# A change to a kernel

A Trainium2 kernel in raw Bass. Each change is traced through the code before it is run; then its result is given, and at the end why.

## The inputs

From the reference program:

~~~python
D_MODEL = 1024
BATCH = 1
SEQ = 512
DEPTH = 1
DEC_BATCH = 8
DEC_SEQ = 16
PAST_LEN = 128
CHUNK = 64
Q_BLOCK = 128
N_MIXERS = 2
SB_HEADS = 16
SB_HEAD_DIM = D_MODEL // SB_HEADS
RW_HEAD_DIM = 64
RW_HEADS = D_MODEL // RW_HEAD_DIM
DECAY_LORA = 64
AAA_LORA = 64
GATE_LORA = 160
N_EXPERTS = 16
N_GROUPS = 4
EXPERTS_PER_GROUP = N_EXPERTS // N_GROUPS
TOP_K = 2
D_EXPERT = 512
NORM_EPS = 1e-6
LNX_EPS = 64e-5
kernel_name = 'hybrid_stickbreak_rwkv7_grouped_moe_stream_step'
_drawn_inputs = setup_inputs
def setup_inputs(seed: int = 0) -> dict:
    key = jax.random.key(seed)
    ks = iter(jax.random.split(key, 48))
    f32 = jnp.float32
    nrm = lambda shape, scale: jax.random.normal(next(ks), shape, f32) * scale
    D = D_MODEL
    return {
        'x_prompt': nrm((BATCH, SEQ, D), 1.0),
        'x_sample': nrm((DEC_BATCH, DEC_SEQ, D), 1.0),
        'cache_sb_k': nrm((DEC_BATCH, PAST_LEN, SB_HEADS, SB_HEAD_DIM), 1.0),
        'cache_sb_v': nrm((DEC_BATCH, PAST_LEN, SB_HEADS, SB_HEAD_DIM), 1.0),
        'state_rw_wkv': nrm((DEC_BATCH, RW_HEADS, RW_HEAD_DIM, RW_HEAD_DIM), 0.5),
        'state_rw_shift': nrm((DEC_BATCH, 1, D), 1.0),
        'c_prompt': nrm((BATCH, D), 1.0),
        'c_sample': nrm((DEC_BATCH, D), 1.0),
        'ada_w': nrm((DEPTH, D, 6 * D), 0.5 * D ** -0.5),
        'ada_b': nrm((DEPTH, 6 * D), 0.02),
        'norm_mix_g': 1.0 + nrm((DEPTH, D), 0.02),
        'norm_ffn_g': 1.0 + nrm((DEPTH, D), 0.02),
        'final_norm_g': 1.0 + nrm((D,), 0.02),
        'sb_w_qkv': nrm((D, 3 * D), D ** -0.5),
        'sb_w_o': nrm((D, D), D ** -0.5),
        'rw_mu': jax.random.uniform(next(ks), (6, D), f32, 0.0, 1.0),
        'rw_w_r': nrm((D, D), D ** -0.5),
        'rw_w_k': nrm((D, D), D ** -0.5),
        'rw_w_v': nrm((D, D), D ** -0.5),
        'rw_w0': jax.random.uniform(next(ks), (D,), f32, -5.0, 0.0),
        'rw_w1': nrm((D, DECAY_LORA), D ** -0.5),
        'rw_w2': nrm((DECAY_LORA, D), 0.5 * DECAY_LORA ** -0.5),
        'rw_a0': nrm((D,), 0.3),
        'rw_a1': nrm((D, AAA_LORA), D ** -0.5),
        'rw_a2': nrm((AAA_LORA, D), 0.5 * AAA_LORA ** -0.5),
        'rw_g1': nrm((D, GATE_LORA), D ** -0.5),
        'rw_g2': nrm((GATE_LORA, D), GATE_LORA ** -0.5),
        'rw_k_k': 0.85 + nrm((D,), 0.02),
        'rw_k_a': 1.0 + nrm((D,), 0.02),
        'rw_r_k': nrm((RW_HEADS, RW_HEAD_DIM), 0.1),
        'rw_lnx_g': 1.0 + nrm((D,), 0.02),
        'rw_lnx_b': nrm((D,), 0.02),
        'rw_w_o': nrm((D, D), D ** -0.5),
        'router_w': nrm((D, N_EXPERTS), D ** -0.5),
        'router_bias': nrm((N_EXPERTS,), 0.01),
        'exp_w_gate': nrm((DEPTH, N_EXPERTS, D, D_EXPERT), D ** -0.5),
        'exp_w_up': nrm((DEPTH, N_EXPERTS, D, D_EXPERT), D ** -0.5),
        'exp_w_down': nrm((DEPTH, N_EXPERTS, D_EXPERT, D), D_EXPERT ** -0.5),
    }
def setup_inputs(seed=0):
    import zlib
    import numpy as np
    out = dict(_drawn_inputs(seed))
    spreads = {}
    factors = {'norm_mix_g': 3.01, 'final_norm_g': 2.883}
    for name, (base, spread) in spreads.items():
        noise = np.random.default_rng([zlib.crc32(name.encode()), seed]).standard_normal(out[name].shape)
        drawn = base * np.exp(spread * noise) if base else spread * noise
        out[name] = __import__('jax').numpy.asarray(drawn.astype(out[name].dtype))
    for name, factor in factors.items():
        out[name] = (out[name] * factor).astype(out[name].dtype)
    return out
~~~

## The kernel

This version passes the check below. Parts that the changes do not touch are left out, as marked.

~~~python
from contextlib import ExitStack
import concourse.bass as bass
from concourse import mybir
F32 = mybir.dt.float32
I32 = mybir.dt.int32
BF16 = mybir.dt.bfloat16
F32R = mybir.dt.float32r
ALU = mybir.AluOpType
ACT = mybir.ActivationFunctionType
AX_X = mybir.AxisListType.X
P = 128
D = 1024
KD = D // P
SEQ = 512
NS = 8
SS = 16
NSAM = NS * SS
PAST = 128
TOK = SEQ + NSAM
NT = TOK // P
NTP = SEQ // P
NC = 1 + NS
H = 16
HD = 64
NPAIR = H // 2
CW = 32
NG4 = P // CW
ADW = 512
BIAS_ROW = CW - 1
NE = 16
NGRP = 4
EPG = NE // NGRP
FE = 512
KF = FE // P
EPS = 1e-6
SCALE = HD ** -0.5
def stream_step(nc, io):
    with ExitStack() as ctx:
        build(nc, io, ctx)
def build(nc, io, ctx):
    def sb(name, shape, dt=F32, c=ctx):
        return c.enter_context(nc.sbuf_tensor(name, shape, dt))
    def next_place():
        return -(-nc.sbuf_base // 32) * 32
    def sem(name):
        return ctx.enter_context(nc.semaphore(name))
# ... lines 47 to 99 left out
    ZC = 6 * 512
    ZH = ZC // 2
    SELF = 2048 + 256
    PAST_AT = SELF + P
# ... lines 104 to 122 left out
    MAX_SLOTS = NE + 2 * TOK // P - 1
    exp_w = sb("exp_w", [P, 2, 3 * 4096])
# ... lines 125 to 156 left out
    TAB_E, TAB_N = 0, MAX_SLOTS + 1
    TAB_F = TAB_N + 1
    TAB_G = TAB_F + MAX_SLOTS + 1
    TAB_W = TAB_G + MAX_SLOTS + 1
    TAB_L = TAB_W + MAX_SLOTS + 1
    TAB = TAB_L + 1
# ... lines 163 to 174 left out
    phase_r.close()
    x_slot = sb("x_slot", [P, D])
    y_slot = sb("y_slot", [P, D])
    sig = sb("sig", [P, FE])
    hid = sb("hid", [P, FE])
    hidT = sb("hidT", [P, KF, P])
    last_pick_T = sb("last_pick_T", [P, NT * P])
    sb("h2_tok_end", [P, NT * D - 2 * D - 2 * FE - KF * P - NT * P])
    x_slotT_hi = sb("x_slotT_hi", [P, KD, P], F32R)
    x_slotT_lo = sb("x_slotT_lo", [P, KD, P], F32R)
    RING = 4
    UK = KD // RING
    KS = 3
    WUNITS = 2 * RING + KS
    w_lo = sb("w_lo", [P, RING, UK * FE], F32R)
    last_pick = nc.alloc_sbuf_tensor_at("last_pick", [P, NT, P], F32, offset=sq_tmp_at, align_bytes=32)
    first_pick = nc.alloc_sbuf_tensor_at("first_pick", [P, NT, P], F32, offset=tmp_at, align_bytes=32)
    lane = nc.alloc_sbuf_tensor_at("lane", [P, P], I32, offset=tmp_at + 4 * NT * P, align_bytes=32)
    lane_f = nc.alloc_sbuf_tensor_at("lane_f", [P, P], F32, offset=tmp_at + 4 * (NT + 1) * P, align_bytes=32)
    y_last = x_slot
    x_first = sq_tmp
    fetch_i = nc.alloc_sbuf_tensor_at("fetch_i", [P, NT, 2], I32, offset=over_at, align_bytes=32)
    small = cmp4[:, :, :, :].rearrange("p a b c -> p (a b c)")
    limit = small[:, 0:3]
    within = small[:, 8:8 + 2 * NT].rearrange("p (t r) -> p t r", r=2)
# ... lines 200 to 203 left out
    first_at = moved
    w_hi = nc.alloc_sbuf_tensor_at("w_hi", [P, RING, UK * FE], F32R, offset=h_T_at, align_bytes=32)
    early_y = exp_w[:, 0, 0:NT * D].rearrange("p (t n) -> p t n", n=D)
    late_y = exp_w[:, 0, NT * D:2 * NT * D].rearrange("p (t n) -> p t n", n=D)
    g_fin = exp_w[:, 0, 2 * NT * D:2 * NT * D + D]
    TILES = (NT - 1,) + tuple(range(NT - 1))
    g_ffn = tmp
    hidT_hi = nc.alloc_sbuf_tensor_at("hidT_hi", [P, KS, P], F32R, offset=tmp_at, align_bytes=32)
    hidT_lo = nc.alloc_sbuf_tensor_at("hidT_lo", [P, KS, P], F32R, offset=tmp_at + 4 * KS * P, align_bytes=32)
    ZIN = -(-(MAX_SLOTS + 1) // (NPAIR - 1))
    ZOUT = -(-(MAX_SLOTS - NE - 1) // (NPAIR - 1))
    slots_in = nc.dram_tensor("slots_in", [ZIN * (NPAIR - 1) * P, D], F32, kind="Internal").ap()
    slots_out = nc.dram_tensor("slots_out", [(NE + 1 + ZOUT * (NPAIR - 1)) * P, D], F32, kind="Internal").ap()
    slots_in_z = slots_in.rearrange("(p n) (a c) -> p (n a) c", p=P, a=2)
    slots_out_z = slots_out[NE * P:, :].rearrange("(p n) (a c) -> p (n a) c", p=P, a=2)
    def zero_rows(n):
        return zeros[:, :].unsqueeze(1).to_broadcast([P, 2 * n, D // 2])
    z = ctx.enter_context(nc.psum_tensor("z", [P, ZC], F32))
    fill_ps = ctx.enter_context(nc.psum_tensor("fill_ps", [P, 2, 512], F32))
    turned_pick = z[:, 2048:2048 + NT * P]
    def zb(b, a=0, e=512):
        return z[:, 512 * b + a:512 * b + e]
    def blocks_of(buf, first, step, n):
        lo = first - first % step
        return buf[:, lo:lo + step * n].rearrange("p (n c) -> p n c", c=step)[:, :, first % step:first % step + P]
    def two_of(buf, first, step):
        return bass.AP(tensor=buf, offset=first, ap=[[ZC, P], [step, 2], [1, P]])
# ... lines 231 to 286 left out
    sums_lo_ready = sem("sums_lo_ready")
    tri_ready = sem("tri_ready")
    sel_ready = sem("sel_ready")
    logw_ready = sem("logw_ready")
    w_ready = sem("w_ready")
    w_masked = sem("w_masked")
    o_ready = sem("o_ready")
    o_kept = sem("o_kept")
    rows_loaded = sem("rows_loaded")
    exp_loaded = [sem(f"{c}_loaded") for c in ("gate", "up", "down")]
    x_slot_loaded = sem("x_slot_loaded")
    second_loaded = sem("second_loaded")
    last_down_loaded = sem("last_down_loaded")
    y_slot_stored = sem("y_slot_stored")
    zeros_stored = sem("zeros_stored")
    consts_b = sem("consts_b")
    scattered = sem("scattered")
    gathered = [sem(f"gathered{t}") for t in range(NT)]
    bias_loaded = sem("bias_loaded")
    rows_mm = sem("rows_mm")
    rows_kept = sem("rows_kept")
    rows_kept_act = sem("rows_kept_act")
    rows_hi_ready = sem("rows_hi_ready")
    rows_lo_ready = sem("rows_lo_ready")
    o_hi_ready = sem("o_hi_ready")
# ... lines 312 to 333 left out
    table_set = sem("table_set")
    lo_ready = sem("lo_ready")
    unit_used = sem("unit_used")
    x_hi_ready = sem("x_hi_ready")
# ... lines 338 to 343 left out
    hidT_hi_ready = sem("hidT_hi_ready")
    hidT_kept = sem("hidT_kept")
    down_ready = sem("down_ready")
# ... lines 347 to 353 left out
    pick_ready = sem("pick_ready")
# ... lines 355 to 367 left out
    def phase_b_sync(sp):
# ... lines 369 to 381 left out
        for i in range(2):
            sp.wait_ge(exp_loaded[i], 16)
            load_expert(sp, i, 1, 1, None)
        sp.wait_ge(scattered, 16 * 2 * NT)
        sp.wait_ge(x_slotT_mm, 1)
        sp.dma_start(y_slot[:, :], slots_in[P:2 * P, :]).then_inc(second_loaded, 16)
        sp.dma_start(x_slot[:, :], slots_in[2 * P:3 * P, :]).then_inc(x_slot_loaded, 16)
        sp.wait_ge(rows_mm, 8)
        load_expert(sp, 2, 0, 0, None)
        sp.wait_ge(exp_loaded[2], 16)
        load_expert(sp, 2, 1, 1, None)
        sp.wait_ge(slots_known, 1)
        m = sp.value_load(slot_tab[0:1, TAB_N:TAB_N + 1], min_val=NE - 2, max_val=MAX_SLOTS - 2)
        def next_of(j, off=0):
            after = sp.value_load(slot_tab[0:1, bass.ds(j + TAB_F + off, 1)], min_val=2, max_val=NE)
            then = sp.value_load(slot_tab[0:1, bass.ds(j + TAB_F + off + 1, 1)], min_val=2, max_val=NE)
            fetch = sp.value_load(slot_tab[0:1, bass.ds(j + TAB_G + off, 1)], min_val=2, max_val=NE - 1)
            return fetch, then != after
        def fetch_over(i, j, fetch, cond):
            sp.wait_ge(exp_loaded[i], 16 * (j + 2))
            sp.nop(nofuse=True)
            load_expert(sp, i, fetch, fetch % 2, cond)
        def load_slot(j):
            sp.wait_ge(x_slotT_mm, j)
            sp.nop(nofuse=True)
            sp.dma_start(x_slot[:, :], slots_in[bass.ds(j * P, P), :]).then_inc(x_slot_loaded, 16)
        first = next_of(0)
        sp.wait_ge(lo_ready, RING)
        fetch_over(0, 0, *first)
        sp.wait_ge(lo_ready, 2 * RING)
        fetch_over(1, 0, *first)
        with sp.Fori(1, m) as j:
            before, now = next_of(j - 1), next_of(j)
            sp.wait_ge(lo_ready, units_before(j) + RING)
            fetch_over(0, j, *now)
            load_slot(j + 2)
            sp.wait_ge(lo_ready, units_before(j) + 2 * RING)
            fetch_over(1, j, *now)
            sp.wait_ge(down_ready, j)
            sp.nop(nofuse=True)
            fetch_over(2, j - 1, *before)
        before = next_of(m, -1)
        sp.wait_ge(lo_ready, units_before(m) + 2 * RING + KS)
        sp.nop(nofuse=True)
        sp.wait_ge(exp_loaded[2], 16 * (m + 1))
        sp.nop(nofuse=True)
        load_down(sp, *before, range(0, KS), exp_loaded[2])
        sp.wait_ge(down_ready, m)
        sp.nop(nofuse=True)
        load_down(sp, *before, range(KS, KF), last_down_loaded)
        sp.wait_ge(x_slot_loaded, 16 * m)
        sp.nop(nofuse=True)
        for i in range(3):
            sp.wait_ge(exp_loaded[i], 16 * (m + 2))
            sp.nop(nofuse=True)
        for t in TILES:
            sp.wait_ge(gathered[t], 16)
        sp.dma_start(g_fin, io["final_norm_g"].unsqueeze(0).to_broadcast([P, D])).then_inc(rows_loaded, 16)
        for i, t in enumerate(TILES):
            sp.wait_ge(y_ready, i + 1)
            dst = yp_v[:, t, :] if t < NTP else ys_v
            sp.dma_start(dst, early_y[:, t, :]).then_inc(y_stored, 16)
        sp.wait_ge(y_stored, 16 * NT)
    def load_expert(sp, i, e, b, cond):
        more = {} if cond is None else {"cond": cond}
        dst = exp_w[:, bass.ds(b, 1), i * 4096:(i + 1) * 4096].rearrange("p b (k f) -> p b k f", f=(FE, FE, D)[i])
        src = io[("exp_w_gate", "exp_w_up", "exp_w_down")[i]][0].rearrange("e (p k) f -> p e k f", p=P)
        sp.dma_start(dst, src[:, bass.ds(e, 1)], **more).then_inc(exp_loaded[i], 16)
    def load_down(sp, e, cond, ks, done):
        dst = exp_w[:, bass.ds(e % 2, 1), 8192 + ks[0] * D:8192 + ks[0] * D + len(ks) * D].rearrange("p b (k f) -> p b k f", f=D)
        src = io["exp_w_down"][0].rearrange("e (p k) f -> p e k f", p=P)
        sp.dma_start(dst, src[:, bass.ds(e, 1), ks[0]:ks[0] + len(ks)], cond=cond).then_inc(done, 16)
    def units_before(j):
        return 0 if isinstance(j, int) and j == 0 else j * WUNITS - KS
    def raw_unit(b, u):
        return exp_w[:, bass.ds(b, 1), u * UK * FE:(u + 1) * UK * FE]
    def hi_unit(act, b, u):
        act.activation(w_hi[:, u % RING, :].unsqueeze(1), raw_unit(b, u), ACT.Copy).then_inc(hi_ready, 1)
    def lo_unit(dve, b, u):
        dve.tensor_tensor(w_lo[:, u % RING, :].unsqueeze(1), raw_unit(b, u), w_hi[:, u % RING, :].bitcast(F32).unsqueeze(1),
                          ALU.subtract).then_inc(lo_ready, 1)
    def slot_expert(eng, j):
        return eng.value_load(slot_tab[0:1, bass.ds(j, 1)], min_val=0, max_val=NE - 1)
    def slot_fetched(eng, j):
        return eng.value_load(slot_tab[0:1, bass.ds(j + TAB_W, 1)], min_val=16, max_val=16 * (MAX_SLOTS + 2))
    def phase_b_pool(pool):
        pool.wait_ge(o_ready, NPAIR)
# ... lines 469 to 486 left out
        for t in range(NT):
            for r in range(2):
                pool.indirect_dma_start(out=slots_in[:, :], out_offset=bass.IndirectOffsetOnAxis(ap=row_i[:, t, r:r + 1], axis=0),
                                        in_=h2_tok[:, t, :], in_offset=None).then_inc(scattered, 16)
        pool.wait_ge(slots_known, 1)
# ... lines 492 to 496 left out
        def step(ins):
            nonlocal steps
            steps += 1
            ins.then_inc(pick_step, 1)
            pool.wait_ge(pick_step, steps)
# ... lines 502 to 520 left out
        for t in range(NT):
            pool.tensor_scalar(last_pick[:, t, :], lane_f[:, :], last_at[:, t:t + 1], last_gate[:, t:t + 1],
                               ALU.is_equal, ALU.mult).then_inc(pick_ready, 1)
        for i in range(2):
            pool.wait_ge(exp_loaded[i], 16 * (m + 2))
            pool.nop(nofuse=True)
        pool.wait_ge(lo_ready, units_before(m) + 2 * RING)
        pool.nop(nofuse=True)
        pool.wait_ge(y_slot_stored, 16 * (m + 1))
        pool.nop(nofuse=True)
        def gather_early(ts):
            for t in ts:
                pool.indirect_dma_start(out=early_y[:, t, :], out_offset=None, in_=slots_out[:, :],
                                        in_offset=bass.IndirectOffsetOnAxis(ap=fetch_i[:, t, 0:1], axis=0)
                                        ).then_inc(early_gathered[t], 16)
        gather_early(TILES[0:2])
        pool.wait_ge(exp_loaded[2], 16 * (m + 1))
        pool.nop(nofuse=True)
        pool.wait_ge(y_slot_stored, 16 * (m + 2))
        pool.nop(nofuse=True)
        gather_early(TILES[2:])
        for t in TILES:
            pool.indirect_dma_start(out=late_y[:, t, :], out_offset=None, in_=slots_out[:, :],
                                    in_offset=bass.IndirectOffsetOnAxis(ap=fetch_i[:, t, 1:2], axis=0)
                                    ).then_inc(gathered[t], 16)
    def rms(act, src, dst, done, count):
        act.activation(sq_tmp[:, :], src, ACT.Square, accum_out=dst).then_inc(sq_ready, 1)
        act.wait_ge(sq_ready, count)
        act.activation(dst, dst, ACT.Sqrt, scale=1.0 / D, bias=eps1[:, 0:1]).then_inc(done, 1)
    def phase_b_act(act):
        for r, dst in ((1, gate1), (3, shift2)):
            act.wait_ge(rows_mm, r + 1)
            act.activation(dst[:, 1, :], pair_ps(r), ACT.Copy).then_inc(rows_kept_act, 1)
        for k in range(NPAIR):
            if k < NPAIR - 1:
# ... lines 556 to 560 left out
        def squares_of(t):
            act.wait_ge(proj_added, NT + t + 1)
            rms(act, x_tok[:, t, :], std2[:, t:t + 1], std2_ready, NT + t + 2)
        def keep_h2T(u):
            act.wait_ge(h2T_mm, u + 1)
            act.activation(h_T[:, :, u * P:(u + 1) * P], turned_h2(u).rearrange("p (k c) -> p k c", c=P),
                           ACT.Copy).then_inc(h2T_kept, 1)
        def keep_logits(u):
            act.wait_ge(route_mm, u + 1)
            if u:
                act.wait_ge(logits_ready, u)
            act.activation(logits_T[:, :], fill_ps[:, 1, 0:P], ACT.Copy).then_inc(route_kept, 1)
# ... lines 573 to 605 left out
        for r in (6, 7):
            act.wait_ge(rows_mm, r + 1)
            act.activation(gate2[:, r - 6, :], pair_ps(r), ACT.Copy).then_inc(rows_kept_act, 1)
        act.wait_ge(exp_loaded[0], 16)
        for u in range(RING):
            hi_unit(act, 0, u)
# ... lines 612 to 624 left out
        def this_up(j):
            if isinstance(j, int):
                b = 0
                act.wait_ge(exp_loaded[1], 16)
            else:
                b = slot_expert(act, j) % 2
                act.wait_ge(exp_loaded[1], slot_fetched(act, j))
            for u in range(RING):
                act.wait_ge(unit_used, units_before(j) + u + 1)
                hi_unit(act, b, RING + u)
            act.wait_ge(unit_used, units_before(j) + RING)
            if isinstance(j, int):
                act.wait_ge(scattered, 16 * 2 * NT)
# ... lines 638 to 640 left out
        def last_down(j):
            b = slot_expert(act, j - 1) % 2
            act.wait_ge(exp_loaded[2], slot_fetched(act, j - 1))
            act.wait_ge(hidT_mm, j)
            act.activation(hidT_hi[:, :, :], fill_ps[:, 0, 0:KS * P].rearrange("p (k c) -> p k c", c=P),
                           ACT.Copy).then_inc(hidT_hi_ready, 1)
            for u in range(KS):
                act.wait_ge(unit_used, units_before(j) + RING + u + 1)
                hi_unit(act, b, 2 * RING + u)
        def next_x_hi(j):
            act.wait_ge(x_slotT_mm, j + 2)
            act.wait_ge(unit_used, units_before(j) + 2 * RING)
            act.activation(x_slotT_hi[:, :, :], z[:, 2048:3072].rearrange("p (k c) -> p k c", c=P),
                           ACT.Copy).then_inc(x_hi_ready, 1)
        def next_gate(j, us=range(RING)):
            b = slot_expert(act, j + 1) % 2
            act.wait_ge(exp_loaded[0], slot_fetched(act, j + 1))
            for u in us:
                if isinstance(j, int):
                    act.wait_ge(unit_used, RING + u + 1)
                else:
                    act.wait_ge(unit_used, units_before(j) + 2 * RING + min(u + 1, KS))
                hi_unit(act, b, u)
        def keep_y(j):
            act.wait_ge(down_ready, j + 1)
            act.wait_ge(y_slot_stored, 16 * (j + 1))
            act.activation(y_slot[:, :], z[:, 1024:2048], ACT.Copy).then_inc(y_slot_kept, 1)
            act.wait_ge(y_slot_kept, j + 2)
            act.nop(nofuse=True)
            act.dma_start(slots_out[bass.ds(j * P, P), :], y_slot[:, :]).then_inc(y_slot_stored, 16)
        this_up(0)
        next_gate(0, range(RING - 1))
        next_x_hi(0)
        next_gate(0, range(RING - 1, RING))
        with act.Fori(1, m + 1) as j:
            act.wait_ge(table_set, j + 1)
            act.activation(zero_a[:, :], eps1[:, :], ACT.Sigmoid).then_inc(table_set, 1)
            this_up(j)
            last_down(j)
            next_x_hi(j)
            next_gate(j)
            keep_y(j - 1)
        act.wait_ge(table_set, m + 2)
        act.activation(zero_a[:, :], eps1[:, :], ACT.Sigmoid).then_inc(table_set, 1)
        b = slot_expert(act, m + 1) % 2
        act.wait_ge(exp_loaded[1], slot_fetched(act, m + 1))
        for u in range(RING):
            act.wait_ge(unit_used, units_before(m + 1) + u + 1)
            hi_unit(act, b, RING + u)
            if u == 1:
                keep_y(m)
        act.wait_ge(unit_used, units_before(m + 1) + RING)
        act.wait_ge(hid_ready, m + 2)
        act.activation(sig[:, :], zb(0), ACT.Sigmoid).then_inc(gate_sig, 1)
        act.wait_ge(pick_turned, 1)
        act.activation(last_pick_T[:, :], turned_pick, ACT.Copy).then_inc(pick_kept, 1)
        act.wait_ge(table_set, m + 3)
        act.activation(zero_a[:, :], eps1[:, :], ACT.Sqrt).then_inc(table_set, 1)
        act.wait_ge(down_ready, m + 2)
        act.wait_ge(y_slot_stored, 16 * (m + 2))
        for i, c in enumerate((1, 0)):
            if i:
                act.wait_ge(last_y_kept, 1)
            act.activation(y_slot[:, 512 * c:512 * c + 512], zb(2 + c), ACT.Copy).then_inc(last_y_plain, 1)
        for i, t in enumerate(TILES):
            act.wait_ge(final_step if t == NT - 1 else last_mm, 1 if t == NT - 1 else i + 1)
            rms(act, x_tok[:, t, :] if t == NT - 1 else last_ps(i), std2[:, t:t + 1], std3_ready, 2 * NT + i + 2)
    def rest_of_wo(dve, c, k):
        cols = slice(c * D // 2, (c + 1) * D // 2)
        dve.wait_ge(wo_hi_ready, c * NPAIR + k + 1)
        dve.tensor_tensor(wo_lo[:, k, cols], w_o[:, k, cols], wo_hi[:, k, :].bitcast(F32),
                          ALU.subtract).then_inc(wo_lo_ready, 1)
    def keep_rows(dve, rs):
        for r in rs:
            kind, part = r // 2, r % 2
            dve.wait_ge(rows_mm, r + 1)
            if kind == 2:
                dve.wait_ge(rows_loaded, 48)
                dve.scalar_tensor_tensor(out=scale2[:, part, :], in0=pair_ps(r), scalar=1.0, in1=g_ffn[:, :],
                                         op0=ALU.add, op1=ALU.mult).then_inc(rows_kept, 1)
            else:
                dst = {0: gate1, 1: shift2}[kind]
                dve.tensor_copy(dst[:, part, :], pair_ps(r)).then_inc(rows_kept, 1)
    def add_projected(dve, q):
        c, t = divmod(q, NT)
        cols = slice(c * D // 2, (c + 1) * D // 2)
        dve.wait_ge(proj_ready, q + 1)
        if q == 0:
            dve.wait_ge(rows_kept, 4)
            dve.wait_ge(rows_kept_act, 2)
        else:
            dve.wait_ge(proj_added, q)
        dve.tensor_tensor(tmp[:, cols], proj_ps(q), gate1[:, t // NTP, cols], ALU.mult).then_inc(proj_kept, 1)
        dve.wait_ge(proj_kept, q + 1)
        dve.tensor_tensor(x_tok[:, t, cols], x_tok[:, t, cols], tmp[:, cols], ALU.add).then_inc(proj_added, 1)
    def phase_b_dve(dve):
        n_step = [0]
        def step(ins):
            n_step[0] += 1
            ins.then_inc(route_step, 1)
            dve.wait_ge(route_step, n_step[0])
# ... lines 742 to 747 left out
        def normed(u, halves):
            part = u // NTP
            dve.wait_ge(std2_ready, u + 1)
            step(dve.reciprocal(rstd[:, u:u + 1], std2[:, u:u + 1]))
            n = D // halves
            for cols in [slice(n * i, n * i + n) for i in range(halves)]:
                step(dve.scalar_tensor_tensor(out=h2_tok[:, u, cols], in0=x_tok[:, u, cols], scalar=rstd[:, u:u + 1],
                                              in1=scale2[:, part, cols], op0=ALU.mult, op1=ALU.mult))
                dve.tensor_tensor(h2_tok[:, u, cols], h2_tok[:, u, cols], shift2[:, part, cols], ALU.add).then_inc(h2_ready, 1)
        add_projected(dve, NT)
        dve.wait_ge(sq_ready, NT + 1)
# ... lines 759 to 775 left out
        def ranks(v, n, out):
            for j in range(EPG):
                for lo, hi, op in ((0, j, ALU.is_gt), (j + 1, EPG, ALU.is_ge)):
                    if hi > lo:
                        ins = dve.tensor_tensor(cmp4[:, 0:n, lo:hi, j], v[:, :, j:j + 1].to_broadcast([P, n, hi - lo]),
                                                v[:, :, lo:hi], op)
            step(ins)
            step(dve.tensor_reduce(out, cmp4[:, 0:n], AX_X, ALU.add))
# ... lines 784 to 842 left out
        for u in range(2, RING):
            dve.wait_ge(hi_ready, u + 1)
            lo_unit(dve, 0, u)
        def gate_of(r, src):
            step(dve.tensor_tensor(r_tmp[:, :, :], src[:, :, :], row_f[:, :, r:r + 1].to_broadcast([P, NT, NE]), ALU.is_equal))
            step(dve.tensor_tensor(r_tmp[:, :, :], r_tmp[:, :, :], s_e[:, :, :], ALU.mult))
            dve.tensor_reduce(gates12[:, :, r], r_tmp[:, :, :], AX_X, ALU.add).then_inc(gates_known, 1)
            dve.wait_ge(gates_known, r + 1)
# ... lines 851 to 854 left out
        def keep_slotT(j):
            rows_T = z[:, 2048:3072].rearrange("p (k c) -> p k c", c=P)
            dve.wait_ge(x_hi_ready, j + 1)
            dve.tensor_tensor(x_slotT_lo[:, :, :], rows_T, x_slotT_hi[:, :, :].bitcast(F32),
                              ALU.subtract).then_inc(x_slotT_kept, 1)
        def rest_of_up(j, us=range(RING)):
            b = 0 if isinstance(j, int) else slot_expert(dve, j) % 2
            for u in us:
                dve.wait_ge(hi_ready, units_before(j) + RING + u + 1)
                lo_unit(dve, b, RING + u)
        def rest_of_down(j, us):
            b = slot_expert(dve, j - 1) % 2
            for u in us:
                dve.wait_ge(hi_ready, units_before(j) + 2 * RING + u + 1)
                lo_unit(dve, b, 2 * RING + u)
        def keep_split_hidT(j):
            whole = fill_ps[:, 0, :].rearrange("p (k c) -> p k c", c=P)
            dve.wait_ge(hidT_hi_ready, j + 1)
            dve.tensor_copy(hidT[:, KS:KF, :], whole[:, KS:KF, :])
            dve.tensor_tensor(hidT_lo[:, :, :], whole[:, 0:KS, :], hidT_hi[:, :, :].bitcast(F32),
                              ALU.subtract).then_inc(hidT_kept, 1)
        def keep_hidT(j):
            dve.wait_ge(hidT_mm, j + 1)
            dve.tensor_copy(hidT[:, :, :], fill_ps[:, 0, :].rearrange("p (k c) -> p k c", c=P)).then_inc(hidT_kept, 1)
        def gate_by_sig(j):
            dve.wait_ge(gate_sig, j + 1)
            dve.tensor_tensor(sig[:, :], sig[:, :], zb(0), ALU.mult).then_inc(sig_step, 1)
        def keep_hid(j):
            dve.wait_ge(sig_step, j + 1)
            dve.wait_ge(unit_used, units_before(j) + 2 * RING)
            dve.tensor_tensor(hid[:, :], sig[:, :], zb(1), ALU.mult).then_inc(hid_ready, 1)
        def rest_of_gate(j, us=range(RING)):
            b = slot_expert(dve, j) % 2
            for u in us:
                dve.wait_ge(hi_ready, units_before(j) + u + 1)
                lo_unit(dve, b, u)
        rest_of_up(0, range(1))
        gate_of(1, rows)
        rest_of_up(0, range(1, RING))
        gate_by_sig(0)
        rest_of_gate(1, range(RING - 1))
        keep_slotT(1)
        rest_of_gate(1, range(RING - 1, RING))
        dve.wait_ge(slots_known, 1)
        m = dve.value_load(slot_tab[0:1, TAB_N:TAB_N + 1], min_val=NE - 2, max_val=MAX_SLOTS - 2)
        dve.wait_ge(scattered, 16 * 2 * NT)
        dve.tensor_copy(zero_f[:, :], eps1[:, :]).then_inc(hid_ready, 1)
        keep_hid(0)
        with dve.Fori(1, m + 1) as j:
            rest_of_up(j)
            keep_split_hidT(j - 1)
            gate_by_sig(j)
            rest_of_down(j, range(KS))
            keep_hid(j)
            keep_slotT(j + 1)
            rest_of_gate(j + 1)
        def gated_y(buf, t, r, done):
            dve.wait_ge((early_gathered, gathered)[r][t], 16)
            dve.scalar_tensor_tensor(out=buf[:, t, :], in0=buf[:, t, :], scalar=gates12[:, t, r:r + 1],
                                     in1=gate2[:, t // NTP, :], op0=ALU.mult, op1=ALU.mult).then_inc(done, 1)
        def add_early(i):
            t = TILES[i]
            dve.wait_ge(early_step, i + 1)
            dve.tensor_tensor(x_tok[:, t, :], x_tok[:, t, :], early_y[:, t, :], ALU.add).then_inc(x_added[i], 1)
        def add_late(i):
            t = TILES[i]
            dve.wait_ge(late_step, i + 1)
            dve.wait_ge(x_added[i], 1)
            dve.tensor_tensor(x_tok[:, t, :], x_tok[:, t, :], late_y[:, t, :], ALU.add).then_inc(all_but_last[i], 1)
        def finish(i):
            t = TILES[i]
            dve.wait_ge(std3_ready, i + 1)
            step(dve.reciprocal(rstd[:, t:t + 1], std2[:, t:t + 1]))
            dve.scalar_tensor_tensor(out=early_y[:, t, :], in0=last_ps(i) if i else x_tok[:, t, :], scalar=rstd[:, t:t + 1],
                                     in1=g_fin, op0=ALU.mult, op1=ALU.mult).then_inc(y_ready, 1)
        dve.wait_ge(rows_kept_act, 4)
        dve.wait_ge(pick_ready, NT)
        keep_hidT(m)
        rest_of_up(m + 1, range(2))
        gated_y(early_y, TILES[0], 0, early_step)
        rest_of_up(m + 1, range(2, RING))
        gate_by_sig(m + 1)
        gated_y(early_y, TILES[1], 0, early_step)
        add_early(0)
        keep_hid(m + 1)
        keep_hidT(m + 1)
        add_early(1)
        for i in range(2, NT):
            gated_y(early_y, TILES[i], 0, early_step)
            add_early(i)
        dve.wait_ge(x_slot_loaded, 16 * m)
        dve.wait_ge(down_ready, m + 2)
        for c in range(2):
            if c:
                dve.wait_ge(last_y_plain, 1)
            dve.tensor_tensor(y_last[:, 512 * c:512 * c + 512], zb(2 + c), gate2[:, 0, 512 * c:512 * c + 512],
                              ALU.mult).then_inc(last_y_kept, 1)
        for i in range(3):
            gated_y(late_y, TILES[i], 1, late_step)
            if i == 0:
                add_late(i)
        dve.wait_ge(all_but_last[0], 1)
        dve.wait_ge(last_mm, 1)
        dve.tensor_tensor(late_y[:, NT - 1, :], last_ps(0), gate2[:, 1, :], ALU.mult).then_inc(sample_step, 1)
# ... lines 959 to 969 left out
    def pair_ps(r):
        b = (2, 4, 0)[r % 3] if r < 6 else 2 * (r - 5)
        return z[:, 512 * b:512 * b + 1024]
    def proj_ps(q):
        return fill_ps[:, q, :] if q < 2 else zb(q % 4)
    def project_out(pe, q, ks=range(NPAIR)):
        def acc(lhsT, rhs, start=False, stop=False):
            return pe.matmul(proj_ps(q), lhsT, rhs, start=start, stop=stop, skip_group_check=True)
        c, t = divmod(q, NT)
# ... lines 979 to 997 left out
    def turned_h2(u):
        return z[:, 0:1024] if u == NT - 1 else z[:, 2048:3072]
    def last_ps(i):
        if i == 2:
            return fill_ps[:, :, :].rearrange("p a n -> p (a n)")
        b = (0, 4, None, 2, 0)[i]
        return z[:, 512 * b:512 * b + 1024]
    def phase_b_pe(pe):
        def acc(out, lhsT, rhs, start=False, stop=False):
            return pe.matmul(out, lhsT, rhs, start=start, stop=stop, skip_group_check=True)
        def spread(r):
            kind, part = r // 2, r % 2
            for c in range(2):
                j, out = 2 * kind + c, pair_ps(r)[:, 512 * c:512 * c + 512]
                if kind < 3:
                    pe.wait_ge(rows_lo_ready, j + 1)
                    acc(out, sel_tok_r[:, part, :], rows_hi[:, j, :], start=True)
                    mm = acc(out, sel_tok_r[:, part, :], rows_lo[:, j, :], stop=True)
                else:
                    mm = acc(out, sel_tok_r[:, part, :].bitcast(F32), mod_rows[:, j, :], start=True, stop=True)
            mm.then_inc(rows_mm, 1)
# ... lines 1019 to 1033 left out
        spread(5)
        def turn_h2(u, ks=range(KD)):
            pe.wait_ge(h2_ready, u + 1 + ks[0] // 4)
            if u == NT - 1:
                pe.wait_ge(proj_kept, 2 * NT)
            elif u:
                pe.wait_ge(h2T_kept, u)
            else:
                pe.wait_ge(rows_kept, 4)
            for k in ks:
                mm = pe.transpose(turned_h2(u)[:, k * P:(k + 1) * P], h2_tok[:, u, k * P:(k + 1) * P], ident[:, :])
            mm.then_inc(h2T_mm, 1)
        def route(u):
            pe.wait_ge(h2T_kept, u + 1)
            if u:
                pe.wait_ge(route_kept, u)
            for k in range(KD):
                if u == NT - 1 and k == 4:
                    pe.wait_ge(h2T_kept, NT + 1)
                g = k % NG4
                mm = acc(fill_ps[CW * g:CW * g + CW, 1, 0:P], router_w[:, k, :],
                         h_T[:, k, u * P:(u + 1) * P], start=(k < NG4), stop=(k >= NG4))
            mm.then_inc(route_mm, 1)
        def sum_route(u):
            pe.wait_ge(route_kept, u + 1)
            acc(fill_ps[:, 0, NE * u:NE * (u + 1)], logits_T[:, :], expert_sel[:, :],
                start=(u == 0), stop=True).then_inc(logits_ready, 1)
# ... lines 1061 to 1089 left out
        mm.then_inc(places_mm, 1)
        def turn_slot(src):
            for k in range(KD):
                mm = pe.transpose(z[:, 2048 + k * P:2048 + (k + 1) * P], src[:, :].rearrange("p (c k) -> p k c", k=KD)[:, k, :],
                                  ident[:, :])
            mm.then_inc(x_slotT_mm, 1)
# ... lines 1096 to 1103 left out
        def half_in(j, i, us=range(RING)):
            for u in us:
                pe.wait_ge(lo_ready, units_before(j) + i * RING + u + 1)
                ks = range(UK * u, UK * (u + 1))
                for k in ks:
                    cols = slice((k - UK * u) * FE, (k - UK * u + 1) * FE)
                    acc(zb(i), x_slotT_hi[:, k, :], w_hi[:, u, cols], start=(k == 0))
                    acc(zb(i), x_slotT_hi[:, k, :], w_lo[:, u, cols])
                if i == 0 and u == 0:
                    pe.wait_ge(x_slotT_kept, j + 1)
                for k in ks:
                    cols = slice((k - UK * u) * FE, (k - UK * u + 1) * FE)
                    mm = acc(zb(i), x_slotT_lo[:, k, :], w_hi[:, u, cols], stop=(k == KD - 1))
                mm.then_inc(unit_used, 1)
        def turn_hid(j):
            pe.wait_ge(hid_ready, j + 2)
            for k in range(KF):
                mm = pe.transpose(fill_ps[:, 0, k * P:(k + 1) * P], hid[:, :].rearrange("p (c k) -> p k c", k=KF)[:, k, :], ident[:, :])
            mm.then_inc(hidT_mm, 1)
        def next_slot(j):
            pe.wait_ge(x_slot_loaded, 16 * j)
            turn_slot(x_slot)
        def split_out(j):
            b = slot_expert(pe, j - 1) % 2
            pe.wait_ge(exp_loaded[2], slot_fetched(pe, j - 1))
            pe.wait_ge(y_slot_kept, j)
            pe.wait_ge(hidT_kept, j)
            for k in range(KS):
                pe.wait_ge(lo_ready, units_before(j) + 2 * RING + k + 1)
                for c in range(2):
                    cols = slice(c * 512, c * 512 + 512)
                    acc(zb(2 + c), hidT_hi[:, k, :], w_hi[:, k, cols], start=(k == 0))
                    acc(zb(2 + c), hidT_hi[:, k, :], w_lo[:, k, cols])
                    mm = acc(zb(2 + c), hidT_lo[:, k, :], w_hi[:, k, cols])
                mm.then_inc(unit_used, 1)
            for k in range(KS, KF):
                for c in range(2):
                    mm = acc(zb(2 + c), hidT[:, k, :],
                             exp_w[:, bass.ds(b, 1), 8192 + k * D + c * 512:8192 + k * D + (c + 1) * 512], stop=(k == KF - 1))
            mm.then_inc(down_ready, 1)
        def out(j):
            b = slot_expert(pe, j) % 2
            pe.wait_ge(exp_loaded[2], slot_fetched(pe, j))
            pe.wait_ge(y_slot_kept, j + 1)
            pe.wait_ge(hidT_kept, j + 1)
            for c in range(2):
                for k in range(KF):
                    mm = acc(zb(2 + c), hidT[:, k, :],
                             exp_w[:, bass.ds(b, 1), 8192 + k * D + c * 512:8192 + k * D + (c + 1) * 512],
                             start=(k == 0), stop=(k == KF - 1))
            mm.then_inc(down_ready, 1)
        pe.wait_ge(x_hi_ready, 1)
        half_in(0, 0)
# ... lines 1157 to 1170 left out
        pe.wait_ge(x_slotT_kept, m + 2)
        for t in range(NT):
            pe.wait_ge(pick_ready, t + 1)
            mm = pe.transpose(turned_pick[:, t * P:(t + 1) * P], last_pick[:, t, :], ident[:, :])
        mm.then_inc(pick_turned, 1)
        pe.wait_ge(hid_ready, m + 2)
        turn_hid(m)
        half_in(m + 1, 0, range(2))
        out(m)
        half_in(m + 1, 0, range(2, RING))
        half_in(m + 1, 1)
        turn_hid(m + 1)
        pe.wait_ge(last_down_loaded, 16)
        out(m + 1)
        pe.wait_ge(hidT_kept, m + 2)
        def last_rows(i):
            t = TILES[i]
            if i == 4:
                pe.wait_ge(sample_step, 1)
            for c in (0, 1) if i else (1, 0):
                cols = slice(512 * c, 512 * c + 512)
                if i == 0:
                    pe.wait_ge(last_y_plain, 2 - c)
                if i == 1:
                    pe.wait_ge(last_y_kept, c + 1)
                mm = acc(last_ps(i)[:, cols], last_pick_T[:, t * P:(t + 1) * P], (y_last if i else y_slot)[:, cols],
                         start=True, stop=(i == 0))
            return mm
        def other_rows(i):
            if i < 3:
                pe.wait_ge(x_added[i], 1)
                pe.wait_ge(late_step, i + 1)
            else:
                pe.wait_ge(all_but_last[i], 1)
            for src in (x_tok, late_y) if i < 3 else (x_tok,):
                for c in range(2):
                    cols = slice(512 * c, 512 * c + 512)
                    mm = acc(last_ps(i)[:, cols], ident[:, :], src[:, TILES[i], cols], stop=(src is not x_tok or i >= 3))
            mm.then_inc(last_mm, 1)
        pe.wait_ge(pick_kept, 1)
# ... lines 1211 to 1219 left out
    FILLS = 9
    block = ctx.enter_context(nc.Block())
    @block.sync
    def _(sp):
# ... lines 1224 to 1232 left out
        def load_pair(p, first):
            if not first:
                sp.wait_ge(fill_ready, (p - 1) * FILLS + 4)
            for c in range(3):
                sp.dma_start(w_pair[:, c], qkv_v[:, :, bass.ds(p * P + c * D, P)]).then_inc(wqkv_loaded[c], 16)
            if not first:
                sp.wait_ge(fill_ready, (p - 1) * FILLS + 6)
            sp.dma_start(past_k[:, :, :], ck_v[:, :, bass.ds(p * P, P)]).then_inc(past_k_loaded, 16)
        def store_pair(p):
            sp.wait_ge(fill_kept, (p + 1) * FILLS)
            c = bass.ds(p * P, P)
            sp.dma_start(kp_v[:, :, c], k_tok[:, 0:NTP, :]).then_inc(kv_stored, 16)
            sp.dma_start(vp_v[:, :, c], v_tok[:, 0:NTP, :]).then_inc(kv_stored, 16)
            sp.dma_start(ks_v[:, c], k_tok[:, NTP, :]).then_inc(kv_stored, 16)
            sp.dma_start(vs_v[:, c], v_tok[:, NTP, :]).then_inc(kv_stored, 16)
# ... lines 1248 to 1252 left out
        load_pair(1, False)
        def serve_pair(p, more, w_o_too=False):
            sp.dma_start(slots_in_z[:, bass.ds(p * 2 * ZIN, 2 * ZIN), :], zero_rows(ZIN)).then_inc(zeros_stored, 16)
            sp.dma_start(slots_out_z[:, bass.ds(p * 2 * ZOUT + 2, 2 * ZOUT), :], zero_rows(ZOUT)).then_inc(zeros_stored, 16)
            store_pair(p)
            if more:
                load_pair(p + 2, False)
            sp.wait_ge(o_ready, p + 1)
            sp.dma_start(past_v[:, :, :], cv_v[:, :, bass.ds((p + 1) * P, P)]).then_inc(past_v_loaded, 16)
            if w_o_too:
                sp.wait_ge(fill_ready, NPAIR * FILLS)
                sp.dma_start(w_o[:, 0:NPAIR // 2], wo_v[:, 0:NPAIR // 2]).then_inc(wo_loaded, 16)
            sp.wait_ge(ada_mm, p + 5)
            sp.dma_start(ada_w[:, 0], ada_v[:, :, bass.ds((p + 5) * ADW, ADW)]).then_inc(ada_loaded[0], 16)
        with sp.Fori(0, NPAIR - 2) as p:
            serve_pair(p, True)
# ... lines 1269 to 1273 left out
    def _(pool):
# ... lines 1275 to 1299 left out
        def causal(buf, half):
            for first, step, n in (((0, 512, 3), (1408, 512, 1)), ((1536, 384, 2), (2048, 256, 4)))[half]:
                v = buf[:, first:first + P] if n == 1 else blocks_of(buf, first, step, n)
                last = pool.affine_select(out=v, in_=v, compare_op=ALU.is_gt, fill=0.0, base=0,
                                          pattern=[[0, n], [1, P]] if n > 1 else [[1, P]], channel_multiplier=-1)
            return last
        def mask(buf, ready, done, p):
            pool.wait_ge(ready, 2 * p + 1)
            pool.nop(nofuse=True)
            causal(buf, 0).then_inc(done, 1)
            pool.wait_ge(ready, 2 * p + 2)
            pool.nop(nofuse=True)
            causal(buf, 1).then_inc(done, 1)
            pool.wait_ge(done, 3 * p + 2)
            pool.nop(nofuse=True)
            v = blocks_of(buf, SELF, 512, 2).rearrange("p a (s q) -> p a s q", s=NS)
            pool.affine_select(out=v, in_=v, compare_op=ALU.is_ge, fill=0.0, base=0,
                               pattern=[[0, 2], [-SS, NS], [0, SS]], channel_multiplier=1).then_inc(done, 1)
        with pool.Fori(0, NPAIR) as p:
            mask(ew_sp, sp_ready, sp_masked, p)
# ... lines 1320 to 1322 left out
    def _(act):
# ... lines 1324 to 1334 left out
        def split_w(p, cs=range(3)):
            for c in cs:
                act.wait_ge(wqkv_loaded[c], 16 * (p + 1))
                act.activation(wp_hi[:, c], w_pair[:, c], ACT.Copy).then_inc(wp_hi_ready, 1)
# ... lines 1339 to 1346 left out
        split_w(1)
        def attend(p, split, last=False):
            halves = (slice(0, ZH), slice(ZH, ZC))
            if last:
# ... lines 1351 to 1381 left out
            act.activation(o_T[:, bass.ds(p, 1), 0:SEQ], zb(0).unsqueeze(1), ACT.Copy)
            act.activation(o_T[:, bass.ds(p, 1), SEQ:TOK], zb(1, 0, P).unsqueeze(1), ACT.Copy).then_inc(o_kept, 1)
            if split:
                split_w(p + 2)
# ... lines 1386 to 1395 left out
    def _(dve):
# ... lines 1397 to 1419 left out
        def split_w(p, cs=range(3)):
            for c in cs:
                dve.wait_ge(wp_hi_ready, 3 * p + c + 1)
                dve.tensor_tensor(wp_lo[:, c], w_pair[:, c], wp_hi[:, c].bitcast(F32), ALU.subtract).then_inc(wp_lo_ready, 1)
# ... lines 1424 to 1477 left out
        def keep_slice(p):
            dve.wait_ge(ada_mm, p + 5)
            dve.tensor_copy(mod_rows[:, bass.ds(p, 1), :], fill_ps[:, 1, :].unsqueeze(1)).then_inc(ada_kept, 1)
        def rest_of_o(k):
            dve.wait_ge(o_hi_ready, k + 1)
            dve.tensor_tensor(o_lo[:, k, :], o_T[:, k, :], o_hi[:, k, :].bitcast(F32), ALU.subtract).then_inc(o_lo_ready, 1)
# ... lines 1484 to 1562 left out
    def _(pe):
        def ada_slice(src, out):
            for k in range(KD):
                g = k % NG4
                mm = pe.matmul(out[CW * g:CW * g + CW, :], c_T[:, k, :], src[:, k, :],
                               start=(k < NG4), stop=(k >= NG4), skip_group_check=True)
            return mm
        def transposes(srcs, out):
            for i, s in enumerate(srcs):
                mm = pe.transpose(out[:, i * P:(i + 1) * P], s, ident[:, :])
            return mm
# ... lines 1574 to 1579 left out
        def slice_by_channel(j):
            pe.wait_ge(ada_kept, j + 1)
            for k in range(4 * j, 4 * j + 4):
                mm = pe.matmul(fill_ps[:, 0, k * NC:(k + 1) * NC], mod_rows[:, j, (k % 4) * P:(k % 4 + 1) * P],
                               sum_sel[:, :], start=(k == 0), stop=True, skip_group_check=True)
            return mm
# ... lines 1586 to 1598 left out
        for k in (6, 7):
            pe.wait_ge(hT_ready, k - 5)
            transposes([xs[t][:, k * P:(k + 1) * P] for t in range(NTP)], zb(k % 6)).then_inc(xsT_ready, 1)
        def project(p, f, first=False):
            out = fill_ps[:, f % 2, :]
            if f == 0 and not first:
# ... lines 1605 to 1634 left out
            mm.then_inc(fill_ready, 1)
        def acc(out, lhsT, rhs, start=False, stop=False):
            return pe.matmul(out, lhsT, rhs, start=start, stop=stop, skip_group_check=True)
        def acc(out, lhsT, rhs, start=False, stop=False):
            return pe.matmul(out, lhsT, rhs, start=start, stop=stop, skip_group_check=True)
        def scores(p):
            pe.wait_ge(fill_kept, (p + 1) * FILLS)
            pe.wait_ge(o_kept, p + 1)
            def score(h, bank, a, k, queries, start):
                d = slice(HD * h, HD * h + HD)
                n = queries.stop - queries.start
                return acc(zb(bank + h, a, a + n), k[d], q_T[d, queries], start=start)
# ... lines 1647 to 1698 left out
        def modulate(p):
            pe.wait_ge(ada_loaded[0], 16 * (p + 2))
            ada_slice(ada_w[:, 0], fill_ps[:, 1, :]).then_inc(ada_mm, 1)
# ... lines 1702 to 1737 left out
_INS = ["x_prompt", "x_sample", "cache_sb_k", "cache_sb_v", "c_prompt", "c_sample", "ada_w", "ada_b",
        "norm_mix_g", "norm_ffn_g", "final_norm_g", "sb_w_qkv", "sb_w_o", "router_w", "router_bias",
        "exp_w_gate", "exp_w_up", "exp_w_down"]
_OUTS = {"y_prompt": (1, SEQ, D), "y_sample": (NS, SS, D), "k_prompt": (1, SEQ, H, HD), "v_prompt": (1, SEQ, H, HD),
         "k_sample": (NS, SS, H, HD), "v_sample": (NS, SS, H, HD)}
def kernel(**inputs):
# ... lines 1744 to 1747 left out
    arrays, io = {}, {}
    for name in _INS:
        a = _np.ascontiguousarray(inputs[name])
        arrays[f"in_{name}"] = a
        io[name] = nc.dram_tensor(f"in_{name}", a.shape, mybir.dt.from_np(a.dtype), kind="ExternalInput").ap()
    for name, shape in _OUTS.items():
        io[name] = nc.dram_tensor(f"out_{name}", shape, F32, kind="ExternalOutput").ap()
# ... lines 1755 to 1759 left out
~~~

## The check

Each version is built for the chip and then run in the instruction-level simulator with its race detector on. The run must end, and the outputs must be finite and agree with the reference within bounds. A version can fail by a data race, a semaphore race, a deadlock, NaN or inf, wrong values, a read of memory that it has not written, or a refusal by the build. The simulator fills memory that was never written with NaN and refuses most reads of bytes that still belong to an earlier tile.

## Change 1, to the kernel above

~~~diff
--- before.py
+++ after.py
@@ -184,7 +184,7 @@
     x_slotT_lo = sb("x_slotT_lo", [P, KD, P], F32R)
     RING = 4
     UK = KD // RING
-    KS = 3
+    KS = KF
     WUNITS = 2 * RING + KS
     w_lo = sb("w_lo", [P, RING, UK * FE], F32R)
     last_pick = nc.alloc_sbuf_tensor_at("last_pick", [P, NT, P], F32, offset=sq_tmp_at, align_bytes=32)
@@ -296,7 +296,6 @@
     exp_loaded = [sem(f"{c}_loaded") for c in ("gate", "up", "down")]
     x_slot_loaded = sem("x_slot_loaded")
     second_loaded = sem("second_loaded")
-    last_down_loaded = sem("last_down_loaded")
     y_slot_stored = sem("y_slot_stored")
     zeros_stored = sem("zeros_stored")
     consts_b = sem("consts_b")
@@ -417,7 +416,7 @@
             load_slot(j + 2)
             sp.wait_ge(lo_ready, units_before(j) + 2 * RING)
             fetch_over(1, j, *now)
-            sp.wait_ge(down_ready, j)
+            sp.wait_ge(lo_ready, units_before(j) + 2 * RING + KS)
             sp.nop(nofuse=True)
             fetch_over(2, j - 1, *before)
         before = next_of(m, -1)
@@ -425,10 +424,7 @@
         sp.nop(nofuse=True)
         sp.wait_ge(exp_loaded[2], 16 * (m + 1))
         sp.nop(nofuse=True)
-        load_down(sp, *before, range(0, KS), exp_loaded[2])
-        sp.wait_ge(down_ready, m)
-        sp.nop(nofuse=True)
-        load_down(sp, *before, range(KS, KF), last_down_loaded)
+        load_expert(sp, 2, before[0], before[0] % 2, before[1])
         sp.wait_ge(x_slot_loaded, 16 * m)
         sp.nop(nofuse=True)
         for i in range(3):
@@ -447,10 +443,6 @@
         dst = exp_w[:, bass.ds(b, 1), i * 4096:(i + 1) * 4096].rearrange("p b (k f) -> p b k f", f=(FE, FE, D)[i])
         src = io[("exp_w_gate", "exp_w_up", "exp_w_down")[i]][0].rearrange("e (p k) f -> p e k f", p=P)
         sp.dma_start(dst, src[:, bass.ds(e, 1)], **more).then_inc(exp_loaded[i], 16)
-    def load_down(sp, e, cond, ks, done):
-        dst = exp_w[:, bass.ds(e % 2, 1), 8192 + ks[0] * D:8192 + ks[0] * D + len(ks) * D].rearrange("p b (k f) -> p b k f", f=D)
-        src = io["exp_w_down"][0].rearrange("e (p k) f -> p e k f", p=P)
-        sp.dma_start(dst, src[:, bass.ds(e, 1), ks[0]:ks[0] + len(ks)], cond=cond).then_inc(done, 16)
     def units_before(j):
         return 0 if isinstance(j, int) and j == 0 else j * WUNITS - KS
     def raw_unit(b, u):
@@ -661,8 +653,11 @@
                 else:
                     act.wait_ge(unit_used, units_before(j) + 2 * RING + min(u + 1, KS))
                 hi_unit(act, b, u)
-        def keep_y(j):
-            act.wait_ge(down_ready, j + 1)
+        def keep_y(j, whole=False):
+            if whole:
+                act.wait_ge(down_ready, 1)
+            else:
+                act.wait_ge(unit_used, units_before(j + 1) + 2 * RING + KS)
             act.wait_ge(y_slot_stored, 16 * (j + 1))
             act.activation(y_slot[:, :], z[:, 1024:2048], ACT.Copy).then_inc(y_slot_kept, 1)
             act.wait_ge(y_slot_kept, j + 2)
@@ -688,7 +683,7 @@
             act.wait_ge(unit_used, units_before(m + 1) + u + 1)
             hi_unit(act, b, RING + u)
             if u == 1:
-                keep_y(m)
+                keep_y(m, whole=True)
         act.wait_ge(unit_used, units_before(m + 1) + RING)
         act.wait_ge(hid_ready, m + 2)
         act.activation(sig[:, :], zb(0), ACT.Sigmoid).then_inc(gate_sig, 1)
@@ -696,7 +691,7 @@
         act.activation(last_pick_T[:, :], turned_pick, ACT.Copy).then_inc(pick_kept, 1)
         act.wait_ge(table_set, m + 3)
         act.activation(zero_a[:, :], eps1[:, :], ACT.Sqrt).then_inc(table_set, 1)
-        act.wait_ge(down_ready, m + 2)
+        act.wait_ge(down_ready, 2)
         act.wait_ge(y_slot_stored, 16 * (m + 2))
         for i, c in enumerate((1, 0)):
             if i:
@@ -870,7 +865,6 @@
         def keep_split_hidT(j):
             whole = fill_ps[:, 0, :].rearrange("p (k c) -> p k c", c=P)
             dve.wait_ge(hidT_hi_ready, j + 1)
-            dve.tensor_copy(hidT[:, KS:KF, :], whole[:, KS:KF, :])
             dve.tensor_tensor(hidT_lo[:, :, :], whole[:, 0:KS, :], hidT_hi[:, :, :].bitcast(F32),
                               ALU.subtract).then_inc(hidT_kept, 1)
         def keep_hidT(j):
@@ -900,6 +894,7 @@
         dve.wait_ge(scattered, 16 * 2 * NT)
         dve.tensor_copy(zero_f[:, :], eps1[:, :]).then_inc(hid_ready, 1)
         keep_hid(0)
+        dve.wait_ge(pick_ready, NT)
         with dve.Fori(1, m + 1) as j:
             rest_of_up(j)
             keep_split_hidT(j - 1)
@@ -928,7 +923,6 @@
             dve.scalar_tensor_tensor(out=early_y[:, t, :], in0=last_ps(i) if i else x_tok[:, t, :], scalar=rstd[:, t:t + 1],
                                      in1=g_fin, op0=ALU.mult, op1=ALU.mult).then_inc(y_ready, 1)
         dve.wait_ge(rows_kept_act, 4)
-        dve.wait_ge(pick_ready, NT)
         keep_hidT(m)
         rest_of_up(m + 1, range(2))
         gated_y(early_y, TILES[0], 0, early_step)
@@ -943,7 +937,7 @@
             gated_y(early_y, TILES[i], 0, early_step)
             add_early(i)
         dve.wait_ge(x_slot_loaded, 16 * m)
-        dve.wait_ge(down_ready, m + 2)
+        dve.wait_ge(down_ready, 2)
         for c in range(2):
             if c:
                 dve.wait_ge(last_y_plain, 1)
@@ -1134,13 +1128,8 @@
                     cols = slice(c * 512, c * 512 + 512)
                     acc(zb(2 + c), hidT_hi[:, k, :], w_hi[:, k, cols], start=(k == 0))
                     acc(zb(2 + c), hidT_hi[:, k, :], w_lo[:, k, cols])
-                    mm = acc(zb(2 + c), hidT_lo[:, k, :], w_hi[:, k, cols])
+                    mm = acc(zb(2 + c), hidT_lo[:, k, :], w_hi[:, k, cols], stop=(k == KS - 1))
                 mm.then_inc(unit_used, 1)
-            for k in range(KS, KF):
-                for c in range(2):
-                    mm = acc(zb(2 + c), hidT[:, k, :],
-                             exp_w[:, bass.ds(b, 1), 8192 + k * D + c * 512:8192 + k * D + (c + 1) * 512], stop=(k == KF - 1))
-            mm.then_inc(down_ready, 1)
         def out(j):
             b = slot_expert(pe, j) % 2
             pe.wait_ge(exp_loaded[2], slot_fetched(pe, j))
@@ -1180,7 +1169,6 @@
         half_in(m + 1, 0, range(2, RING))
         half_in(m + 1, 1)
         turn_hid(m + 1)
-        pe.wait_ge(last_down_loaded, 16)
         out(m + 1)
         pe.wait_ge(hidT_kept, m + 2)
         def last_rows(i):
~~~

### Trace

1. The diff, in order.
 - `KS = KF` makes KS 4. WUNITS becomes 12, `hidT_hi`/`hidT_lo` become 2048 bytes per partition each, and `hidT_lo` moves to `tmp_at + 2048`.
 - Semaphore `last_down_loaded` goes.
 - SP's loop wait on `down_ready` becomes a `lo_ready` wait. The tail's two part loads become one `load_expert`, and `load_down` goes.
 - ACT `keep_y` waits on `unit_used` in the loop and on `down_ready, 1` for slot m. Two waits `down_ready, m + 2` become 2 (ACT, DVE).
 - DVE: the copy into `hidT[:, KS:KF]` goes, and `pick_ready` moves before the loop.
 - PE: `split_out` puts `stop` on the third product and loses its plain tail and its `down_ready` increment. The `last_down_loaded` wait goes.

2. Unit counts. `units_before(j)` is 12j-4: 8 for j=1, 20 for j=2, 12m+8 for m+1. Slot 0 uses 8 units (gate 4, up 4). Trip 1 uses 4 gate (9..12), 4 up (13..16) and 4 down (17..20), which meets `units_before(2)` = 20. Trip m ends at 12m+8. After the loop, `half_in(m + 1, ...)` uses 8 more and `out` uses none. The constants agree.

3. Ring slots. Does a fourth down unit overwrite an up unit still in use? `last_down` waits `units_before(j) + RING + u + 1`. For u=3 and j=1 that is 16, the last up unit, whose slot is 3. `next_gate` waits `+ 2 * RING + min(u + 1, KS)`, so u=3 gives 20, the down unit that held slot 3. `w_lo` is written only after the matching `hi_ready`, which already followed that `unit_used`. The ring is safe. `raw_unit(b, 11)` covers columns 11264..12288, the end of the 12288 columns, so nothing runs outside.

4. Can the fourth unit deadlock? ACT's hi for down u=3 needs `half_in(j, 1)` finished. That needs up lo units, which DVE makes in `rest_of_up(j)` before `rest_of_down`. `gate_by_sig(j)` needs the sigmoid that belongs to `this_up(j)`, before `last_down`. PE's loop order is left out (1157 to 1170), but the counts fix down units after up units. No printed wait closes a cycle.

5. Operands of `split_out`. For k=3 it reads `hidT_hi[:, 3, :]`, `hidT_lo[:, 3, :]`, `w_hi[:, 3, cols]` and `w_lo[:, 3, cols]`. ACT writes `fill_ps[:, 0, 0:512]` into all of `hidT_hi`, and DVE subtracts `whole[:, 0:4]`. Both sides are F32R SBUF operands like chunks 0 to 2, and each output is 512 fp32, one bank. `start=(k == 0)` falls once per c, in different banks 2 and 3, so neither clears the other's bits. The dropped lo*lo product is negligible, as for the other three chunks. Values hold.

6. Bytes under the larger split buffers. `tmp` has D fp32 = 4096 bytes, judged from `tmp[:, cols]` up to 1024. `hidT_hi` takes 0..2048 and `hidT_lo` 2048..4096. Also there are `first_pick` 0..2560, `lane` 2560..3072 and `lane_f` 3072..3584. Formerly `hidT_lo` ended at 3072, so `lane_f` is newly covered. Is Pool still reading it? Pool's last printed reads are the five `last_pick` instructions, each with `.then_inc(pick_ready, 1)`. DVE now waits `pick_ready, NT` before the Fori, and the first `hidT_lo` write is in trip 1. That wait closes the overlap.

7. ACT has no such wait, and it newly writes 1536..2048, part of `first_pick` tile 3. Its write needs `hidT_mm` 1, hence PE `hid_ready` 2, hence DVE's `keep_hid(0)`, which comes after slot 0's gate and up products. The first pick serves slot 0's rows. Its users are in left-out lines, but slot 0's chain ends before this point, and ACT already overwrote tiles 0 to 2 at the same moment. `lane_f` starts at 3072, beyond ACT's range.

8. Can the earlier `pick_ready` wait hang? Pool gets there after issuing its scatters, and after `slots_known` and its own `pick_step` chain. Its waits on `exp_loaded` at m+2 and on `y_slot_stored` stand after the picks. Lines 502 to 520 are left out; no printed pick operand comes from the DVE loop. DVE has already passed `slots_known` and `scattered`, so the printed text shows no cycle.

9. Down buffer reuse. The SP loop waits `lo_ready` 12j+8, i.e. every down unit of slot j-1 has been subtracted. Each `lo_unit` followed its `hi_ready`, so ACT's reads are complete too. PE no longer reads `exp_w` in `split_out`, so the removed `down_ready` wait guarded nothing more in that buffer. For j=1 the wait is 20, reached in DVE's trip 1. Nothing SP issues later is needed for trip 1: gate, up and `load_slot(3)` precede it.

10. SP tail. It waits `lo_ready` 12m+8, reached by DVE's trip m, then `exp_loaded[2]` at 16(m+1). The loads so far are 2 plus m-1, which is m+1, and the new one makes m+2, matching the later `16 * (m + 2)`. `before` is (fetch, cond), so the arguments match `load_expert(sp, i, e, b, cond)` as `fetch_over` calls it. `out(m + 1)` needs all four chunks, and they now arrive under `exp_loaded[2]`, which `out` waits for through `slot_fetched`. For slot m+1 the expert arrives at the latest with load m+2, when slot m-1's buffer is free. The dropped `last_down_loaded` is replaced.

11. Does `out(m)` read a buffer that this load overwrites? The fetch replaces slot m-1's expert when slot m has another; with experts 13, 14, 15 the load goes to buffer 1 and `out(m)` reads buffer 0. The old tail already loaded the first chunks there before `out(m)`.

12. `keep_y`. In trip j it is called with j-1 and waits 12j-4+8+4 = 12j+8, the increment on the last product of k=3, c=1. The Trainium skill's TensorE page says matmuls complete in program order, so banks 2 and 3 are both complete and idle. `split_out(j + 1)` then waits `y_slot_kept, j + 1`, which `keep_y(j - 1)` supplies. No bank collision between PE and ACT follows. For slot m, `out(m)` is the first `down_ready` increment and `out(m + 1)` the second, so 1 and 2 are exact. No printed `down_ready` wait keeps the old scale.

13. `hidT` and gathers. `hidT` is written whole by `keep_hidT(m)` before `out(m)`, which waits `hidT_kept, m + 1`. In-loop increments give m and `keep_hidT(m)` one more. `gather_early` and the late gathers rest on `lo_ready` 12m+4 (slot m's last up unit) and on `y_slot_stored` m+2, after `out(m)`. They keep their meaning, and `g_fin` follows `gathered`.

14. Weighing. Counts, ring, buffer reuse and renumbered waits agree. The riskiest new access is `hidT_lo` over `lane_f`, closed by the moved `dve.wait_ge(pick_ready, NT)`. What remains is the unseen Pool lines before the picks and PE's unseen loop body. The version is expected to pass.

Verdict before the run: it passes the check (chance of passing: 87 in 100).

### Result

The version passed the check.

## Why change 1 passed

A near version failed with a data race:

~~~text
RaceCondition: Single-core race (core 0)
WRITE(hidT_lo_75) without proper synchronization with prior op READ(lane_f_71) which is Pool instruction #157, but this WRITE is only synchronized with Pool instructions through #122.
[cut]
~~~

From that version to this one:

~~~diff
--- before.py
+++ after.py
@@ -895,4 +895,5 @@
         dve.tensor_copy(zero_f[:, :], eps1[:, :]).then_inc(hid_ready, 1)
         keep_hid(0)
+        dve.wait_ge(pick_ready, NT)
         with dve.Fori(1, m + 1) as j:
             rest_of_up(j)
@@ -923,5 +924,4 @@
                                      in1=g_fin, op0=ALU.mult, op1=ALU.mult).then_inc(y_ready, 1)
         dve.wait_ge(rows_kept_act, 4)
-        dve.wait_ge(pick_ready, NT)
         keep_hidT(m)
         rest_of_up(m + 1, range(2))
~~~

With `KS = KF`, each of `hidT_hi` and `hidT_lo` takes 4 * 4 * 128 = 2048 bytes per partition. `hidT_lo` therefore covers `tmp_at + 2048` to `tmp_at + 4096`, and so all of `lane_f` at `tmp_at + 3072` to `tmp_at + 3584`. With KS at 3 it ended at `tmp_at + 3072`, exactly where `lane_f` starts.

Pool reads `lane_f` in the five `last_pick` instructions, each with `.then_inc(pick_ready, 1)`. DVE writes `hidT_lo` in `keep_split_hidT`, first in trip 1 of its Fori. In the near version `dve.wait_ge(pick_ready, NT)` stood only after that loop, so nothing tied DVE's write to those reads. The message names exactly this pair: WRITE(hidT_lo_75) against READ(lane_f_71), Pool instruction #157, with DVE synchronized with Pool only through #122. That #157 is one of the five picks is likely; the message does not print its opcode.

The passing version places the wait before the Fori. All five increments precede the first `hidT_lo` write, and later waits need not repeat it, since the printed code reads `lane_f` no further. The deciding rule, shown by code and message, is that a write into aliased bytes needs a wait that covers the other engine's last reader.

The trace in hindsight. The forecast was right. Step 6 decided it: it recounted the byte ranges, found `lane_f` newly covered and closed it by the moved wait, which is the pair in the near version's message. One detail of step 13 is false: it rests all the gathers on `y_slot_stored` m+2, after `out(m)`, but `gather_early(TILES[0:2])` is issued after `pool.wait_ge(y_slot_stored, 16 * (m + 1))`, and only the later gathers wait for `16 * (m + 2)`. The diff leaves these waits alone, so the forecast did not turn on it. Step 4 rested on PE's left-out loop body, step 7 on the unprinted users of `first_pick`, and step 8 on Pool's left-out lines before the picks. In the simulator the pass settles all three doubts: no cycle was met, and ACT's wider `hidT_hi` raised no race. It settles nothing about the chip.

To carry over. When a constant enlarges buffers placed by hand at byte offsets, recompute every range in that region, and for each newly covered tensor find its last reader on another engine and the wait that precedes the first new write.
